# A change to a kernel

A Trainium2 kernel in raw Bass. Each change is traced through the code before it is run; then its result is given, and at the end why.

## The inputs

From the reference program:

~~~python
D_MODEL = 2048
BATCH = 1
SEQ = 128
DEPTH = 1
DEC_BATCH = 1
DEC_SEQ = 256
PAST_LEN = 128
GRID_W = 64
D_MIX = D_MODEL
GLA_WIDTH = D_MIX // 2
GLA_HEADS = 4
GLA_DV = GLA_WIDTH // GLA_HEADS
GLA_DK = GLA_DV // 2
GLA_KDIM = GLA_HEADS * GLA_DK
GLA_RANK = 16
GLA_TAU = 16.0
GLA_CHUNK = 64
HY_WIDTH = D_MIX - GLA_WIDTH
HY_ORDER = 2
HY_SHORT = 3
HY_BANDS = 16
HY_PE_DIM = 1 + 2 * HY_BANDS
HY_FILTER_HIDDEN = 64
HY_TARGET = 1e-2
HY_FAST_PCT = 0.3
HY_SLOW_PCT = 1.5
N_GROUPS = 4
EXP_PER_GROUP = 4
N_EXPERTS = N_GROUPS * EXP_PER_GROUP
TOP_K_IN_GROUP = 2
D_EXPERT = D_MODEL // 4
N_IN_COLS = 2 * GLA_KDIM + 2 * GLA_WIDTH + 2 * GLA_RANK + (HY_ORDER + 1) * HY_WIDTH
EPS = 1e-6
kernel_name = 'hybrid_gla_hyena_hmoe_diffusion_step'
~~~

The reference program's inputs, by name, type and shape:

~~~text
x_prompt: float32 [1, 128, 2048]
x_sample: float32 [1, 256, 2048]
c: float32 [1, 2048]
state_gla_fwd: float32 [1, 1, 4, 128, 256]
state_gla_bwd: float32 [1, 1, 4, 128, 256]
c_ctx: float32 [2048]
w_ada: float32 [1, 2048, 12288]
b_ada: float32 [1, 12288]
g_pre_mix: float32 [1, 2048]
g_post_mix: float32 [1, 2048]
g_pre_ffn: float32 [1, 2048]
g_post_ffn: float32 [1, 2048]
w_in: float32 [1, 2048, 6176]
w_dec_f: float32 [1, 16, 512]
b_dec_f: float32 [1, 512]
w_dec_b: float32 [1, 16, 512]
b_dec_b: float32 [1, 512]
g_gla: float32 [1, 256]
hy_conv_w: float32 [1, 3, 3072]
hy_conv_b: float32 [1, 3072]
hy_w1: float32 [1, 33, 64]
hy_b1: float32 [1, 64]
hy_w2: float32 [1, 64, 64]
hy_b2: float32 [1, 64]
hy_w3: float32 [1, 64, 4096]
hy_freq: float32 [1, 64]
hy_bias: float32 [1, 2, 1024]
g_hy: float32 [1, 1024]
w_out: float32 [1, 2048, 2048]
w_router_grp: float32 [1, 2048, 4]
b_router_grp: float32 [1, 4]
w_router_exp: float32 [1, 2048, 16]
b_router_exp: float32 [1, 16]
w_exp_gate: float32 [1, 16, 2048, 512]
w_exp_up: float32 [1, 16, 2048, 512]
w_exp_down: float32 [1, 16, 512, 2048]
~~~

## The kernel

This version passes the check below. Parts that the changes do not touch are left out, as marked.

~~~python
import math
from contextlib import ExitStack
import numpy as np
import concourse.bass as bass
from concourse import mybir
F32 = mybir.dt.float32
I32 = mybir.dt.int32
ALU = mybir.AluOpType
ACT = mybir.ActivationFunctionType
AX = mybir.AxisListType
P = 128
D = 2048
KT = D // P
SEQ, DEC = 128, 256
NT = (SEQ + DEC) // P
TOK = NT * P
COND = [0, 1, 1]
HEADS, DK, DV, CHUNK = 4, 128, 256, 64
NCH = TOK // CHUNK
RANK = 16
TAU = 16.0
HYW = 1024
HALF = HYW // 2
BANDS, HID = 16, 64
PE_DIM = 1 + 2 * BANDS
NG, EPG = 4, 4
NE = NG * EPG
DE = 512
EPS = 1e-6
NCOL = 512
COL_Q, COL_K, COL_V, COL_G = 0, 512, 1024, 2048
COL_LR, COL_HY = 3072, 3104
SLOT = 4096
RING = 3
BLK = 64
MAXB = NE + (2 * TOK - 2) // BLK
# ... lines 37 to 47 left out
    ident = np.eye(P, dtype=np.float32)
# ... lines 49 to 56 left out
    rows = np.concatenate([np.arange(BLK) - BLK, BLK * np.arange(MAXB + 2), BLK * np.arange(TOK // BLK) + 0.5,
                           np.full(MAXB + 1, TOK / P)])
# ... lines 59 to 65 left out
    base = np.concatenate([ident, tri, sel.reshape(P, 2 * P), total, np.tile(rows, (P, 1)), tokens, lower, shifts], 1).astype(np.float32)
# ... lines 67 to 87 left out
    return dict(k_base=base, k_masks=masks, k_dft=dft.astype(np.float32).reshape(P, -1), k_pe=pe, k_decay=decay)
N_ROWS = BLK + MAXB + 2 + TOK // BLK + MAXB + 1
# ... lines 90 to 92 left out
    def op(self, ins, sem=None):
        sem = self.step if sem is None else sem
        ins.then_inc(sem, 1)
        self.n[sem.name] = self.n.get(sem.name, 0) + 1
        self.last = (sem, self.n[sem.name])
    def sync(self):
        self.e.wait_ge(*self.last)
ARENA = 26624
MIX = 6144
AT_ARENA = RING * SLOT
AT_HT = AT_ARENA + ARENA
AT_MOD = AT_HT + KT * TOK
AT_GAIN = AT_MOD + 6 * NCOL
MEM = AT_GAIN + 4 * NCOL
MOE_SLOTS = [0, SLOT, 2 * SLOT, 20480, 30720, 12288, 16384, 34816, 38912]
LOADS_A_EXPERT = 6
def build(nc, T):
    ctx = ExitStack()
    with ctx:
# ... lines 112 to 114 left out
        def S(name):
            if name not in sems:
                sems[name] = ctx.enter_context(nc.semaphore(name))
            return sems[name]
# ... lines 119 to 121 left out
        hT = mem[:, AT_HT:AT_MOD].rearrange("p (k t) -> p k t", k=KT)
        mod = mem[:, AT_MOD:AT_GAIN].rearrange("p (q n) -> p q n", q=6)
        gain = mem[:, AT_GAIN:MEM].rearrange("p (q n) -> p q n", q=4)
        base = sb("base", [P, 4 * P + 32 + N_ROWS + NT + 1 + 32])
        colQ = sb("colQ", [P, 4, 2])
# ... lines 127 to 129 left out
        sT = sb("sT", [P, KT, 32])
        modT = sb("modT", [P, 2, 2, KT])
        colA = sb("colA", [P, 50])
        colB = sb("colB", [P, 96])
# ... lines 134 to 141 left out
        ident, tri = base[:, 0:P], base[:, P:2 * P]
# ... lines 143 to 151 left out
        shift_rows = base[:, at_row + N_ROWS + NT + 1:at_row + N_ROWS + NT + 33]
        ps = ctx.enter_context(nc.psum_tensor("ps", [P, 8, NCOL], F32))
# ... lines 154 to 162 left out
        x_sb = region(2 * MIX, NT, D)
        y_sb = region(3 * MIX, NT, D)
        h_tm = region(0, NT, D)
        w1s = region(24576, HID, rows=PE_DIM)
        w2s = region(24640, 2 * HID, rows=HID)
        pe_sb = region(24768, TOK, rows=PE_DIM)
        ftmp = region(23552, 2, TOK)
        rowsA = region(25856, P, rows=50)
# ... lines 171 to 173 left out
        wlr = region(21504, KT, 2 * RANK)
        wdec = region(22016, 2, NCOL)
        lrT = region(23040, TOK)
# ... lines 177 to 199 left out
        def at(start, *shape, rows=P):
# ... lines 201 to 207 stand in the diff
        rt_at = [AT_GAIN + 544]
# ... lines 209 to 244 left out
        y_dram = nc.dram_tensor("y_slots", [Y_ROWS + 1, D], F32).ap()
        gate_dram = nc.dram_tensor("gate_rows", [2, D], F32).ap()
        prompt_gate = nc.dram_tensor("prompt_gate", [1, D], F32).ap()
        x_rows = [T["x_prompt"][0], T["x_sample"][0, 0:P], T["x_sample"][0, P:2 * P]]
        out_rows = [T["y_prompt"][0], T["y_sample"][0, 0:P], T["y_sample"][0, P:2 * P]]
        uses, used = {}, {b: [] for b in range(8)}
# ... lines 251 to 253 left out
        def wait_read(eng, reader, key):
            eng.wait_ge(S(f"free_{reader}{uses[key][0]}"), nth_read(reader, key))
        def take(pe, bank, key, readers=("dve",)):
            assert key not in uses, key
            if used[bank]:
                for r in uses[used[bank][-1]][1]:
                    wait_read(pe, r, used[bank][-1])
            uses[key] = (bank, readers, len(used[bank]) + 1)
            used[bank].append(key)
        def filled(key):
            return S(f"full{uses[key][0]}")
        def read(eng, key):
            bank, _, nth = uses[key]
            eng.wait_ge(S(f"full{bank}"), nth)
            return bank
        def freed(reader, key):
            return S(f"free_{reader}{uses[key][0]}")
        loads, released = [], []
        def slot_view(slot):
# ... lines 273 to 279 stand in the diff
            return slot_view(slot).rearrange("p (k n) -> p k n", k=8)
        def slot_done(ins, key=None):
            if key is None:
                n = 1 + sum(s is S("ring_used") for s, _ in released)
                ins.then_inc(S("ring_used"), 1)
                released.append((S("ring_used"), n))
            else:
                ins.then_inc(filled(key), 1)
                released.append((filled(key), uses[key][2]))
        def w_block(w, row0, col0):
            return w[row0:row0 + 8 * P, col0:col0 + NCOL].rearrange("(k p) n -> p k n", p=P)
        w_ada, w_in, w_out = T["w_ada"][0], T["w_in"][0], T["w_out"][0]
# ... lines 292 to 308 stand in the diff
        def piece_src(n):
            q, a, b = chunk_place(n // PIECES)
            rows = n % PIECES * 2 * P
            cols = q * D + 2 * a * NCOL
            return w_ada[rows:rows + 2 * P, cols:cols + 2 * NCOL].rearrange("(k p) (j c) -> p k j c", p=P, c=NCOL)[
                :, :, :, b * 256:(b + 1) * 256]
# ... lines 315 to 322 stand in the diff
        def chunk_key(m):
# ... lines 324 to 328 left out
        def _(pe):
            mm, tr = nc.tensor.matmul, nc.tensor.transpose
# ... lines 331 to 334 left out
            def ada_sum(m):
                q, a, b = chunk_place(m)
                key, bank = chunk_key(m), 7
                take(pe, bank, key)
                pe.wait_ge(S("chunk_ready"), m + 1)
                for c in range(2):
                    for j in range(2):
                        r = 32 * (2 * a + j)
                        mi = mm(ps[r:r + 32, bank, b * 256:(b + 1) * 256], one_col[:, c, :],
# ... lines 344 to 364 stand in the diff
                        pe.wait_ge(S("h_scaled"), kt + 1)
# ... lines 366 to 416 stand in the diff
                j = k % 4
# ... lines 418 to 423 stand in the diff
                v = next_slot(pe, w_block(w, kh * 8 * P, col0))
                for m_ in range(n):
# ... lines 426 to 435 stand in the diff
                        else:
                            m = mm(ps[:, banks[m_], :], hT[:, kk, m_ * P:(m_ + 1) * P], v[:, k, :],
                                   start=(kk == 0), stop=(kk == KT - 1))
                        if k == 7 and (m_ < n - 1 or kh == 0):
                            if kh == 1:
                                m.then_inc(filled(bk), 1)
                            if m_ == n - 1:
                                slot_done(m)
                        elif k == 7:
                            slot_done(m, bk)
                        if (m_ * 8 + k + 1) % n == 0:
                            next(head, None)
                    next(turn, None)
                if (key, kh) in ADA_SUMS:
                    ada_sum(ADA_SUMS[key, kh])
# ... lines 451 to 478 stand in the diff
                pe.wait_ge(S("ks_ready"), d + 1)
                for t in range(NT):
# ... lines 481 to 483 left out
                    m.then_inc(filled(f"ks{d}{t}"), 1)
# ... lines 485 to 530 left out
            def hy_turn(hb, part, banks=(2, 3, 2), chunk=None):
                for t in range(NT):
                    if t == 0:
                        wait_read(pe, "dve", f"hy{hb}{part}_3")
                    key, bank = f"zx{hb}{part}{t}", banks[t]
                    toks = slice(0, SEQ) if t == 0 else slice(SEQ + t - 1, TOK, 2)
                    take(pe, bank, key, ("act",))
                    for m_ in range(4):
                        m = tr(ps[:, bank, m_ * P:(m_ + 1) * P], hyT[:, m_, toks], ident)
                    m.then_inc(filled(key), 1)
                    if t == NT - 1 and chunk is not None:
                        ada_sum(chunk)
                    yield
# ... lines 544 to 589 left out
            for hb, part, ho in HYENA_BLOCKS:
# ... lines 591 to 596 left out
                if (hb, part) == (0, 1):
                    head = gla_head(3)
                    next(head)
                    project_half(*where, 0, both, head=head, turn=hy_turn(0, 0, (7, 7, 7)))
# ... lines 601 to 607 stand in the diff
                    conv_back(ho - 1)
# ... lines 609 to 637 left out
# ... lines 638 to 644 stand in the diff
                for g in range(4):
# ... lines 646 to 649 left out
                    for i in range(4):
                        kt = 4 * g + i
# ... lines 652 to 667 left out
            def out_last(t, kh):
# ... lines 669 to 676 left out
                if t < NT - 1 and kh == 1:
                    m.then_inc(filled(key), 1)
                elif t == NT - 1:
# ... lines 680 to 685 stand in the diff
# ... lines 686 to 836 left out
# ... lines 837 to 848 stand in the diff
                pieces[0] += 1
                if n < 4:
                    sp.wait_ge(*released[max(i for i in range(KT) if loads[i][0] == 2)])
                else:
                    sp.wait_ge(S("piece_used"), n - 3)
# ... lines 854 to 856 left out
            for i, (slot, src) in enumerate(loads):
                before = [n for n in range(i) if loads[n][0] == slot]
                if before:
                    sp.wait_ge(*released[before[-1]])
                v = slot_view(slot)
# ... lines 862 to 869 stand in the diff
# ... lines 870 to 916 left out
        def _(pool):
# ... lines 918 to 933 left out
            for c in range(2):
                pool.dma_start(mod[c:P:32, :, :], bias).then_inc(S("in_rows"), 16)
            for i, name in enumerate(("g_pre_mix", "g_post_mix", "g_pre_ffn", "g_post_ffn")):
# ... lines 937 to 943 stand in the diff
            for j in range(4):
                r = 32 * j
                pool.dma_start(wdec[r:r + RANK, 0, :], T["w_dec_f"][0]).then_inc(S("in_dec"), 16)
                pool.dma_start(wdec[r + RANK:r + 2 * RANK, 1, :], T["w_dec_b"][0]).then_inc(S("in_dec"), 16)
            pool.dma_start(masks[:, :, :], T["k_masks"]).then_inc(S("in_masks"), 16)
# ... lines 949 to 975 left out
            for hb in range(2):
                for o in range(2):
                    ho = 2 * hb + o
                    cols = slice(hb * HALF, (hb + 1) * HALF)
                    if ho > 0:
                        pool.wait_ge(S("taps_read"), ho)
                        load_w3(hb, o)
                        if ho == 2:
# ... lines 984 to 990 stand in the diff
            wait_read(pool, "dve", "c32")
            for t in range(NT):
                pool.dma_start(x_sb[:, t, :], x_rows[t]).then_inc(S("in_x_again"), 16)
            pool.wait_ge(S("gate_rows"), 32)
            wait_read(pool, "act", "yT17")
# ... lines 996 to 1004 stand in the diff
            pool.dma_start(wr[:, :, 0:NG], wrg.rearrange("(k p) n -> p k n", p=P)).then_inc(S("in_router"), 16)
# ... lines 1006 to 1011 stand in the diff
# ... lines 1012 to 1047 left out
        def _(act):
            a = Engine(act, S("act_step"))
# ... lines 1050 to 1061 stand in the diff
            for dst, src in ((w1s, T["hy_w1"][0]), (w2s[:, 0:HID], T["hy_w2"][0]), (w2s[:, HID:2 * HID], T["hy_w2"][0]),
# ... lines 1063 to 1073 left out
            def roots(col, n, width):
# ... lines 1075 to 1092 stand in the diff
                b = read(act, key)
# ... lines 1094 to 1113 stand in the diff
            for d in range(2):
# ... lines 1115 to 1320 left out
        def _(dve):
# ... lines 1322 to 1328 left out
                v.sync()
# ... lines 1330 to 1337 stand in the diff
                v.op(ve.tensor_scalar(u, ps[0:n_rows, b, 0:TOK], fcol[0:n_rows, bcol:bcol + 1], fcol[0:n_rows, 2:3],
# ... lines 1339 to 1349 left out
                v.op(ve.tensor_scalar(u, u, PI_SAFE, -PI_SAFE, ALU.min, ALU.max), S("sin_arg"))
            def mod_chunk(m):
                if m == 0:
                    dve.wait_ge(S("in_rows"), 16 * 10)
                b = read(dve, chunk_key(m))
                q, a, h = chunk_place(m)
                r, cols = slice(64 * a, 64 * a + 64), slice(256 * h, 256 * h + 256)
                v.op(ve.tensor_tensor(mod[r, q, cols], mod[r, q, cols], ps[r, b, cols], ALU.add),
# ... lines 1358 to 1371 stand in the diff
                    v.op(ve.tensor_tensor(mod[:, q, :], mod[:, q, :], g, ALU.mult), S("mod_ready"))
            def ada_steps():
                for m in range(CHUNKS):
                    before = [i for i in range(m) if SUMS_AT[i] == SUMS_AT[m]]
                    if before:
                        bank, _, nth = uses[chunk_key(before[-1])]
# ... lines 1378 to 1396 left out
            ada = ada_steps()
# ... lines 1398 to 1425 stand in the diff
                 freed("dve", "modT0"))
            v.sync()
            for kt in range(KT):
                if kt in (0, 8):
                    dve.wait_ge(S("q_read"), kt // 8 + 1)
                if kt == 12:
                    dve.wait_ge(filled("q_3"), uses["q_3"][2])
# ... lines 1433 to 1439 stand in the diff
                    wait_read(dve, "act", f"la{d}{h}")
# ... lines 1441 to 1446 left out
            for d in range(2):
# ... lines 1448 to 1452 left out
                    v.op(ve.tensor_tensor_scan(Bb[d][:, h, s], reset[:, :], Pb[d][:, h, s], 0.0, ALU.mult, ALU.add))
# ... lines 1454 to 1460 stand in the diff
            for d in range(2):
# ... lines 1462 to 1464 left out
                v.op(ve.scalar_tensor_tensor(out=Pb[d], in0=qf, scalar=DK ** -0.5, in1=Pb[d], op0=ALU.mult,
# ... lines 1466 to 1484 stand in the diff
                        dve.wait_ge(S("state_out"), 32 * h)
# ... lines 1486 to 1509 left out
            def meanwhile(h, event):
                if h == 2:
                    run(1)
# ... lines 1513 to 1519 stand in the diff
                meanwhile(h, 4)
# ... lines 1521 to 1588 left out
            def long_conv(ho):
# ... lines 1590 to 1610 left out
                    v.op(ve.tensor_tensor(Yb[:, 2 + i, :], plus, minus, ALU.add), S("Y_ready"))
# ... lines 1612 to 1632 stand in the diff
            run(2)
            short_conv(0, 1, 1)
            inverse_roots(8, NT * HEADS)
            for t in range(NT):
# ... lines 1637 to 1653 stand in the diff
                    short_conv(hb, part, m_)
# ... lines 1655 to 1659 left out
# ... lines 1660 to 1666 stand in the diff
                    b = read(dve, f"h2T{t}{g}")
                    for i in range(4):
                        kt = 4 * g + i
# ... lines 1670 to 1706 left out
            run(16)
# ... lines 1708 to 1725 stand in the diff
            b = read(dve, "router")
# ... lines 1727 to 1886 left out
    T = {name: nc.dram_tensor("in_" + name, a.shape, mybir.dt.from_np(a.dtype), kind="ExternalInput").ap()
         for name, a in arrays.items()}
    for name, shape in _OUTS:
        T[name] = nc.dram_tensor("out_" + name, shape, F32, kind="ExternalOutput").ap()
# ... lines 1891 to 1893 left out
~~~

## The check

Each version is built for the chip and then run in the instruction-level simulator with its race detector on. The run must end, and the outputs must be finite and agree with the reference within bounds. A version can fail by a data race, a semaphore race, a deadlock, NaN or inf, wrong values, a read of memory that it has not written, or a refusal by the build. The simulator fills memory that was never written with NaN and refuses most reads of bytes that still belong to an earlier tile.

## Change 1, to the kernel above

~~~diff
--- before.py
+++ after.py
@@ -201,7 +201,7 @@
             v = mem[0:rows, start:start + int(np.prod(shape))]
             names = "abc"[:len(shape)]
             return v.rearrange(f"p ({' '.join(names)}) -> p {' '.join(names)}", **dict(zip(names, shape)))
-        wq = [at(AT_ARENA + 2 * MIX + 1024, 8, NCOL), at(AT_ARENA, 8, NCOL)]
+        wq = [at(AT_ARENA + MIX, 8, NCOL), at(AT_ARENA + 2 * MIX + 1024, 8, NCOL)]
         q_shift = at(AT_ARENA + 1536, NCOL)
         wr = at(AT_GAIN, KT, 32)
         br = mem[:, AT_GAIN + 512:AT_GAIN + 512 + NG + NE]
@@ -273,7 +273,7 @@
             return ring_mem[:, SLOT * slot:SLOT * (slot + 1)]
         def next_slot(pe, src):
             i = len(loads)
-            slot = i % RING if i < 8 else i % 2
+            slot = i % RING if i < KT else (i - KT + 1) % 2
             nth = 1 + sum(n == slot for n, _ in loads)
             loads.append((slot, src))
             pe.wait_ge(S(f"ring{slot}"), 16 * nth)
@@ -292,17 +292,14 @@
         SCAN = [[(0, None, 0), (1, 0, 1), (2, 2, 3), (3, 3, 4), (4, 4, 5)],
                 [(1, None, 0), (0, 0, 1), (5, 2, 3), (4, 3, 4), (3, 4, 5)]]
         STATE_IN = [{1: 0, 2: 2, 3: 3, 4: 4, 5: 5}, {0: 0, 5: 2, 4: 3, 3: 4, 2: 5}]
-        ADA_KEYS = ["ada0", "ada1"]
-        ADA_BANKS = [6, 7]
         SHIFT, SCALE = 0, 1
-        Q_LOAD_AFTER = {8: 0, 11: 1}
+        Q_LOAD_AFTER = {3: 0, 7: 1}
         CHUNKS, PIECES = 16, 8
-        ADA_SUMS = {("k", 0): 0, ("k", 1): 1, ("v0", 1): 2, ("v1", 0): 3, ("v1", 1): 4, ("g0", 0): 5, ("g0", 1): 6,
-                    ("g1", 0): 7, ("hy00", 0): 8, ("hy00", 1): 9, ("hy01", 1): 10, ("hy10", 0): 12,
-                    ("wo1", 0): 13, ("wo2", 0): 14, ("wo2", 1): 15}
-        PIECES_AFTER = {9: 2, 10: 1, 11: 1, 12: 1, 13: 1, 14: 1, 15: 1, 16: 4, 17: 3, 18: 6, 19: 4, 20: 7, 21: 7, 22: 8,
-                        23: 9, 24: 8, 25: 6, 26: 5, 27: 6, 28: 4, 29: 7, 30: 4, 31: 8, 32: 2, 34: 2, 36: 2, 38: 2,
-                        39: 4, 41: 4, 42: 6, 43: 2}
+        ADA_SUMS = {("v0", 0): 0, ("v0", 1): 1, ("v1", 0): 2, ("v1", 1): 3, ("g0", 0): 4, ("g0", 1): 5, ("g1", 1): 6,
+                    ("hy00", 1): 7, ("hy01", 1): 8, ("hy11", 0): 10, ("wo1", 0): 11, ("wo1", 1): 12, ("wo2", 0): 13,
+                    ("wo2", 1): 14}
+        PIECES_AFTER = {16: 4, 17: 1, 18: 3, 19: 5, 20: 7, 21: 8, 22: 9, 23: 9, 24: 8, 25: 5, 26: 4, 27: 6, 28: 4,
+                        29: 6, 30: 4, 31: 8, 32: 2, 34: 2, 36: 2, 38: 2, 39: 6, 40: 4, 41: 6, 42: 5, 43: 5, 44: 3}
         assert sum(PIECES_AFTER.values()) == CHUNKS * PIECES
         def chunk_place(m):
             return 2 + m // 4, m // 2 % 2, m % 2
@@ -315,8 +312,9 @@
         def piece_view(n):
             at_ = 2 * SLOT + n % 4 * (SLOT // 4)
             return mem[:, at_:at_ + SLOT // 4].rearrange("p (k n) -> p k n", k=2)
-        SUMS_AT = [{0: AT_ARENA + 3 * MIX, 1: AT_ARENA + 2 * MIX, 3: AT_ARENA, 5: AT_ARENA + 1536, 7: AT_ARENA, 8: AT_ARENA + 1536,
-                    10: AT_ARENA + 1536, 14: AT_ARENA + MIX}.get(m, AT_MOD) for m in range(CHUNKS)]
+        SUMS_AT = [{1: AT_ARENA + 2 * MIX, 3: AT_ARENA, 5: AT_ARENA + 1536, 7: AT_ARENA, 8: AT_ARENA + 1536,
+                    10: AT_ARENA + 21504, 12: AT_ARENA + MIX, 14: AT_ARENA + MIX + 1024}.get(m, AT_MOD)
+                   for m in range(CHUNKS)]
         def chunk_sums(m):
             at_ = SUMS_AT[m]
             return mem[:, at_:at_ + 2 * NCOL].rearrange("p (c n) -> p c n", c=2)
@@ -344,21 +342,44 @@
                                 chunk_sums(m)[:, c, j * 256:(j + 1) * 256], start=(c == 0), stop=(c == 1),
                                 skip_group_check=True)
                 mi.then_inc(filled(key), 1)
-            def ada_step(q, a):
-                w = next_slot(pe, w_ada[2 * a * P:2 * (a + 1) * P, q * D:(q + 1) * D].rearrange("(k p) n -> p k n", p=P))
-                bank, key = ADA_BANKS[q], ADA_KEYS[q]
+            def scale_step(h, r):
+                cols = SCALE * D + 2 * h * NCOL
+                w = next_slot(pe, w_ada[4 * r * P:4 * (r + 1) * P, cols:cols + 2 * NCOL].rearrange("(k p) n -> p k n", p=P))
+                if r == 0:
+                    take(pe, 7 - h, f"scale{h}")
+                for kk in range(4):
+                    k = 4 * r + kk
+                    for jj in range(2):
+                        j = 2 * h + jj
+                        m = mm(ps[32 * j:32 * j + 32, 7 - h, :], sT[:, k, :], w[:, 2 * kk + jj, :], start=(k == 0),
+                               stop=(k == KT - 1), skip_group_check=True)
+                slot_done(m, f"scale{h}" if r == 3 else None)
+            def shift_step(a):
+                w = next_slot(pe, w_ada[2 * a * P:2 * (a + 1) * P, SHIFT * D:(SHIFT + 1) * D].rearrange("(k p) n -> p k n", p=P))
                 if a == 0:
-                    take(pe, bank, key)
+                    take(pe, 7, "shift")
                 for k in (2 * a, 2 * a + 1):
                     for j in range(4):
-                        m = mm(ps[32 * j:32 * j + 32, bank, :], sT[:, k, :], w[:, 4 * (k % 2) + j, :], start=(k == 0),
+                        m = mm(ps[32 * j:32 * j + 32, 7, :], sT[:, k, :], w[:, 4 * (k % 2) + j, :], start=(k == 0),
                                stop=(k == KT - 1), skip_group_check=True)
-                slot_done(m, key if k == KT - 1 else None)
+                slot_done(m, "shift" if k == KT - 1 else None)
             def x_turn(kt):
                 take(pe, kt % 2, f"xT{kt}", ("act",))
                 for t in range(NT):
                     m = tr(ps[:, kt % 2, t * P:(t + 1) * P], h_tm[:, t, kt * P:(kt + 1) * P], ident)
                 m.then_inc(filled(f"xT{kt}"), 1)
+            def mod_columns(q, bank):
+                take(pe, bank, f"modT{q}")
+                for m_ in range(4):
+                    m = tr(ps[:, bank, m_ * P:(m_ + 1) * P], mod[:, q, m_ * P:(m_ + 1) * P], ident)
+                m.then_inc(filled(f"modT{q}"), 1)
+            def scale_columns(h):
+                rows = slice(64 * h, 64 * h + 64)
+                pe.wait_ge(S("scale_rows"), h + 1)
+                take(pe, 5, f"scaleT{h}")
+                for m_ in range(4):
+                    m = tr(ps[:, 5, m_ * 64:(m_ + 1) * 64], mod[rows, SCALE, m_ * P:(m_ + 1) * P], ident[rows, rows])
+                m.then_inc(filled(f"scaleT{h}"), 1)
             def q_products(m_, kts):
                 for kt in kts:
                     if m_ == 0:
@@ -366,51 +387,48 @@
                     m = mm(ps[:, m_, 0:TOK], wq[kt // 8][:, kt % 8, m_ * P:(m_ + 1) * P], hT[:, kt, :],
                            start=(kt == 0), stop=(kt == KT - 1))
                 return m
-            def mod_columns(q, bank):
-                take(pe, bank, f"modT{q}")
-                for m_ in range(4):
-                    m = tr(ps[:, bank, m_ * P:(m_ + 1) * P], mod[:, q, m_ * P:(m_ + 1) * P], ident)
-                m.then_inc(filled(f"modT{q}"), 1)
             pe.wait_ge(S("sT_ready"), 2)
-            ada_step(SCALE, 0)
+            scale_step(0, 0)
+            scale_step(0, 1)
             pe.wait_ge(S("in_rowsB"), 32)
             take(pe, 4, "colB")
             tr(ps[:, 4, 0:96], rowsB, ident[0:96, 0:96]).then_inc(filled("colB"), 1)
-            for a in (1, 2, 3):
-                ada_step(SCALE, a)
             pe.wait_ge(S("in_mlp"), 16 * 9)
-            take(pe, 4, "hid1")
-            mm(ps[0:HID, 4, 0:TOK], w1s, pe_sb, start=True, stop=True).then_inc(filled("hid1"), 1)
+            take(pe, 3, "hid1")
+            mm(ps[0:HID, 3, 0:TOK], w1s, pe_sb, start=True, stop=True).then_inc(filled("hid1"), 1)
             pe.wait_ge(S("x_scaled"), NT)
-            for a in (4, 5, 6, 7):
-                ada_step(SCALE, a)
-                for kt in range(4 * (a - 4), 4 * (a - 3)):
-                    x_turn(kt)
-            pe.wait_ge(S("mod_ready"), 1)
-            mod_columns(SCALE, 5)
+            for kt in range(KT):
+                x_turn(kt)
+                if kt in (4, 9):
+                    scale_step(0, 2 + kt // 9)
+            scale_columns(0)
             pe.wait_ge(S("hid_ready"), 1)
-            take(pe, 4, "hid2")
-            mm(ps[:, 4, 0:TOK], w2s, ftmp[0:HID, 1, :], start=True, stop=True).then_inc(filled("hid2"), 1)
-            ada_step(SHIFT, 0)
+            take(pe, 3, "hid2")
+            mm(ps[:, 3, 0:TOK], w2s, ftmp[0:HID, 1, :], start=True, stop=True).then_inc(filled("hid2"), 1)
             pe.wait_ge(S("in_q0"), 16)
             for m_ in range(4):
                 take(pe, m_, f"q_{m_}", ("act",))
                 m = q_products(m_, range(8))
-                if m_ == 3:
-                    m.then_inc(S("q_read"), 1)
-                ada_step(SHIFT, m_ + 1)
-            ada_step(SHIFT, 5)
+                scale_step(1, m_)
+            m.then_inc(S("q_read"), 1)
+            shift_step(0)
+            scale_columns(1)
+            shift_step(1)
             pe.wait_ge(S("in_q1"), 16)
             for m_ in range(4):
                 m = q_products(m_, range(8, 12))
+                if m_ % 2 == 1:
+                    shift_step(2 + m_ // 2)
             m.then_inc(S("q_read"), 1)
-            ada_step(SHIFT, 6)
-            ada_step(SHIFT, 7)
-            for m_ in range(4):
-                if m_ == 2:
-                    wait_read(pe, "dve", ADA_KEYS[SHIFT])
-                    mod_columns(SHIFT, 5)
+            for m_ in range(2):
                 q_products(m_, range(12, KT)).then_inc(filled(f"q_{m_}"), 1)
+                shift_step(4 + m_)
+            shift_step(6)
+            shift_step(7)
+            q_products(2, range(12, KT)).then_inc(filled("q_2"), 1)
+            wait_read(pe, "dve", "shift")
+            mod_columns(SHIFT, 5)
+            q_products(3, range(12, KT)).then_inc(filled("q_3"), 1)
             wait_read(pe, "dve", "modT0")
             take(pe, 6, "qshift", ("act",))
             for k in range(KT):
@@ -418,6 +436,13 @@
                 m = mm(ps[32 * j:32 * j + 32, 6, :], sT[:, k, :], wq[k // 8][:, k % 8, :], start=(k < 4),
                        stop=(k >= KT - 4), skip_group_check=True)
             m.then_inc(filled("qshift"), 1)
+            def q_shift_columns():
+                wait_read(pe, "act", "qshift")
+                take(pe, 6, "colQ", ("act",))
+                for m_ in range(4):
+                    m = mm(ps[:, 6, m_ * 32:m_ * 32 + 32], q_shift[:, m_ * P:(m_ + 1) * P], shift_rows, start=True,
+                           stop=True, skip_group_check=True)
+                m.then_inc(filled("colQ"), 1)
             def project_half(key, kind, w, col0, kh, readers=("act",), between=None, banks=(0, 1, 2, 3),
                              head=iter(()), turn=iter(())):
                 n = 4 if kind == "fm" else NT
@@ -426,10 +451,12 @@
                     bk = f"{key}_{m_}"
                     if kh == 0:
                         take(pe, banks[m_], bk, readers)
-                    if m_ == 2 and between:
+                    if m_ == (1 if key == "k" else 2) and between:
                         between()
                     for k in range(8):
                         kk = kh * 8 + k
+                        if key == "k" and m_ == 0:
+                            pe.wait_ge(S("h_shifted"), kk + 1)
                         if kind == "fm":
                             m = mm(ps[:, banks[m_], 0:TOK], v[:, k, m_ * P:(m_ + 1) * P], hT[:, kk, :],
                                    start=(kk == 0), stop=(kk == KT - 1))
@@ -451,28 +478,26 @@
             def project(key, kind, w, col0, readers=("act",), banks=(0, 1, 2, 3)):
                 for kh in range(2):
                     project_half(key, kind, w, col0, kh, readers, None, banks)
-            pe.wait_ge(S("h_shifted"), KT)
+            where_k = ("k", "fm", w_in, COL_K)
+            project_half(*where_k, 0, between=q_shift_columns, banks=(4, 5, 7, 0))
             pe.wait_ge(S("in_lr"), 16)
-            take(pe, 4, "lr", ("act",))
+            take(pe, 3, "lr", ("act",))
             for k in range(KT):
                 j = k % 4
-                m = mm(ps[32 * j:32 * j + 32, 4, 0:TOK], wlr[:, k, :], hT[:, k, :], start=(k < 4), stop=(k >= KT - 4),
+                m = mm(ps[32 * j:32 * j + 32, 3, 0:TOK], wlr[:, k, :], hT[:, k, :], start=(k < 4), stop=(k >= KT - 4),
                        skip_group_check=True)
             m.then_inc(filled("lr"), 1)
-            wait_read(pe, "act", "qshift")
-            take(pe, 6, "colQ", ("act",))
-            for m_ in range(4):
-                m = mm(ps[:, 6, m_ * 32:m_ * 32 + 32], q_shift[:, m_ * P:(m_ + 1) * P], shift_rows, start=True, stop=True,
-                       skip_group_check=True)
-            m.then_inc(filled("colQ"), 1)
-            wait_read(pe, "act", "lr")
-            pe.wait_ge(S("in_dec"), 128)
-            for d in range(2):
-                for h in range(HEADS):
-                    take(pe, 4 + h % 2, f"la{d}{h}", ("act", "dve"))
-                    mm(ps[:, 4 + h % 2, 0:TOK], wdec[:, d, h * DK:(h + 1) * DK], lrT,
-                       start=True, stop=True).then_inc(filled(f"la{d}{h}"), 1)
-            project("k", "fm", w_in, COL_K)
+            def decay_products():
+                wait_read(pe, "act", "lr")
+                pe.wait_ge(S("in_dec"), 128)
+                for d in range(2):
+                    for h in range(HEADS):
+                        take(pe, 1 + h % 2, f"la{d}{h}", ("act", "dve"))
+                        mm(ps[:, 1 + h % 2, 0:TOK], wdec[:, d, h * DK:(h + 1) * DK], lrT,
+                           start=True, stop=True).then_inc(filled(f"la{d}{h}"), 1)
+                        if h % 2 == 1:
+                            yield
+            project_half(*where_k, 1, banks=(4, 5, 7, 0), turn=decay_products())
             project("v0", "tm", w_in, COL_V)
             project("v1", "tm", w_in, COL_V + NCOL)
             for d in range(2):
@@ -601,7 +626,7 @@
                     project_half(*where, 1, both)
                     continue
                 if ho == 0:
-                    project_half(*where, 0, both, turn=hy_turn(0, 1, (7, 7, 7), 11))
+                    project_half(*where, 0, both, turn=hy_turn(0, 1, (7, 7, 7), 9))
                 else:
                     project_half(*where, 0, both)
                 if ho > 0:
@@ -638,7 +663,7 @@
             out_half(1, 1)
             out_half(2, 0)
             out_half(2, 1)
-            pe.wait_ge(S("mod_ready"), 3)
+            pe.wait_ge(S("mod_ready"), 2)
             mod_columns(4, 6)
             def turn_h2(t):
                 pe.wait_ge(S("x2_scaled"), t + 1)
@@ -680,6 +705,7 @@
                     slot_done(m, key if kh == 1 else None)
             out_last(0, 0)
             out_last(0, 1)
+            ada_sum(15)
             out_last(1, 0)
             out_last(1, 1)
             turn_h2(0)
@@ -837,12 +863,19 @@
             kept_rows(ORDER[2], 4)
         @block.sync
         def _(sp):
+            def small_loads():
+                sp.dma_start(rowsA[0:16, :], T["c_ctx"].rearrange("(k p) -> k p", p=P)).then_inc(S("in_rowsA"), 16)
+                sp.dma_start(rowsA[16:32, :], T["c"][0].rearrange("(k p) -> k p", p=P)).then_inc(S("in_rowsA"), 16)
+                sp.dma_start(rowsA[32:40, :], T["g_hy"][0].rearrange("(k p) -> k p", p=P)).then_inc(S("in_rowsA"), 16)
+                sp.dma_start(rowsA[40:42, :], T["g_gla"][0].rearrange("(k p) -> k p", p=P)).then_inc(S("in_rowsA"), 16)
+                sp.dma_start(rowsA[42:46, :], T["b_dec_f"][0].rearrange("(k p) -> k p", p=P)).then_inc(S("in_rowsA"), 16)
+                sp.dma_start(rowsA[46:50, :], T["b_dec_b"][0].rearrange("(k p) -> k p", p=P)).then_inc(S("in_rowsA"), 16)
+                sp.dma_start(base[:, :], T["k_base"]).then_inc(S("in_base"), 16)
             def load_q(kh):
-                if kh == 0:
+                if kh == 1:
                     sp.wait_ge(S("x_scaled"), NT)
-                else:
-                    sp.wait_ge(filled(f"xT{KT - 1}"), uses[f"xT{KT - 1}"][2])
                 sp.dma_start(wq[kh], w_block(w_in, kh * 8 * P, COL_Q)).then_inc(S(f"in_q{kh}"), 16)
+            small_loads()
             pieces = [0]
             def load_piece():
                 n = pieces[0]
@@ -862,8 +895,6 @@
                 if len(src.shape) == 3:
                     v = v.rearrange("p (k n) -> p k n", k=src.shape[1])
                 sp.dma_start(v, src).then_inc(S(f"ring{slot}"), 16)
-                if i == 0:
-                    sp.dma_start(base[:, :], T["k_base"]).then_inc(S("in_base"), 16)
                 if i in Q_LOAD_AFTER:
                     load_q(Q_LOAD_AFTER[i])
                 for _ in range(PIECES_AFTER.get(i, 0)):
@@ -937,7 +968,7 @@
                 for c in range(2):
                     pool.dma_start(gain[c:P:32, i, :], T[name].rearrange("a (j n) -> (a j) n", j=4)
                                    ).then_inc(S("in_rows"), 16)
-            pool.wait_ge(S("h_scaled"), 1)
+            pool.wait_ge(S("h_scaled"), 9)
             pool.dma_start(wlr, w_in[:, COL_LR:COL_LR + 2 * RANK].rearrange("(k p) n -> p k n", p=P)
                            ).then_inc(S("in_lr"), 16)
             pool.wait_ge(S("wdec_zero"), 1)
@@ -984,7 +1015,7 @@
                             pool.dma_start(decay, T["k_decay"][:, :, cols]).then_inc(S("in_decay"), 16)
                         pool.wait_ge(S("G_done"), ho)
                     pool.dma_start(biasr, T["hy_bias"][0, o:o + 1, cols].broadcast_to([P, HALF])).then_inc(S("in_bias"), 16)
-            pool.wait_ge(S("mod_ready"), 2)
+            pool.wait_ge(S("mod_ready"), 1)
             for c in range(2):
                 pool.dma_start(gate_dram[c].rearrange("(j n) -> j n", j=4), mod[c:P:32, 2, :]
                                ).then_inc(S("gate_rows"), 16)
@@ -996,9 +1027,6 @@
             for t in range(NT):
                 pool.dma_start(y_sb[:, t, :], gate_dram[COND[t]:COND[t] + 1, :].broadcast_to([P, D])
                                ).then_inc(S("in_gate"), 16)
-            pool.wait_ge(S("mod_ready"), 4)
-            pool.dma_start(prompt_gate.rearrange("o (j n) -> (o j) n", j=4), mod[0:P:32, 5, :]
-                           ).then_inc(S("prompt_gate_row"), 16)
             g.op(nc.gpsimd.memset(wr, 0.0))
             g.sync()
             wrg, wre = T["w_router_grp"][0], T["w_router_exp"][0]
@@ -1006,6 +1034,9 @@
             pool.dma_start(wr[:, :, NG:NG + NE], wre.rearrange("(k p) n -> p k n", p=P)).then_inc(S("in_router"), 16)
             pool.dma_start(br[:, 0:NG], T["b_router_grp"].broadcast_to([P, NG])).then_inc(S("in_router"), 16)
             pool.dma_start(br[:, NG:NG + NE], T["b_router_exp"].broadcast_to([P, NE])).then_inc(S("in_router"), 16)
+            pool.wait_ge(S("mod_ready"), 3)
+            pool.dma_start(prompt_gate.rearrange("o (j n) -> (o j) n", j=4), mod[0:P:32, 5, :]
+                           ).then_inc(S("prompt_gate_row"), 16)
             pool.wait_ge(S("h_stored"), 16 * NT)
             pool.wait_ge(S("tables_ready"), 1)
             wait_read(pool, "dve", "index")
@@ -1050,12 +1081,8 @@
             A = nc.scalar.activation
             def load(dst, src, sem):
                 act.dma_start(dst, src).then_inc(S(sem), 16)
-            for rows, src in ((slice(0, 16), T["c_ctx"]), (slice(16, 32), T["c"][0]), (slice(32, 40), T["g_hy"][0]),
-                              (slice(40, 42), T["g_gla"][0]), (slice(42, 46), T["b_dec_f"][0]),
-                              (slice(46, 50), T["b_dec_b"][0])):
-                load(rowsA[rows, :], src.rearrange("(k p) -> k p", p=P), "in_rowsA")
             for t in range(NT):
-                load(x_sb[:, t, :], x_rows[t], "in_x")
+                load(x_sb[:, t, :], x_rows[t], f"in_x{t}")
             load(rowsB[0:72, :], T["hy_conv_w"][0].rearrange("j (m p) -> (j m) p", p=P), "in_rowsB")
             load(rowsB[72:96, :], T["hy_conv_b"][0].rearrange("(m p) -> m p", p=P), "in_rowsB")
             b2, freq = T["hy_b2"].rearrange("a h -> h a"), T["hy_freq"].rearrange("a h -> h a")
@@ -1075,18 +1102,17 @@
                 a.sync()
                 s = stat[:, col:col + n]
                 a.op(A(s, s, ACT.Sqrt, bias=stat[:, 62:63], scale=1.0 / width), S("rms"))
-            act.wait_ge(S("in_x"), 16 * NT)
             for t in range(NT):
+                act.wait_ge(S(f"in_x{t}"), 16)
                 squares(x_sb[:, t, :], h_tm[:, t, :], t)
             act.wait_ge(S("eps_ready"), 1)
             roots(0, NT, D)
-            act.wait_ge(S("sin_arg"), 1)
-            a.op(A(ftmp[0:HID, 1, :], ftmp[0:HID, 0, :], ACT.Sin), S("hid_ready"))
-            def h_columns(name):
-                for kt in range(KT):
-                    b = read(act, f"{name}{kt}")
-                    a.op(A(hT[:, kt, :], ps[:, b, 0:TOK], ACT.Copy), freed("act", f"{name}{kt}"))
-            h_columns("xT")
+            for kt in range(KT):
+                b = read(act, f"xT{kt}")
+                a.op(A(hT[:, kt, :], ps[:, b, 0:TOK], ACT.Copy), freed("act", f"xT{kt}"))
+                if kt == 9:
+                    act.wait_ge(S("sin_arg"), 1)
+                    a.op(A(ftmp[0:HID, 1, :], ftmp[0:HID, 0, :], ACT.Sin), S("hid_ready"))
             act.wait_ge(S("sin_arg"), 2)
             a.op(A(hdn[:, :], ftmp[:, 0, :], ACT.Sin), S("hdn_ready"))
             def copy_out(key, dst, func=ACT.Copy):
@@ -1094,20 +1120,18 @@
                 n = dst.shape[-1]
                 a.op(A(dst, ps[:, b, 0:n], func), freed("act", key))
             copy_out("qshift", q_shift)
-            copy_out("lr", lrT)
             b = read(act, "colQ")
             a.op(A(colQ[:, :, :], ps[:, b, 0:4 * 32].rearrange("p (m n) -> p m n", n=32)[:, :, 0:2], ACT.Copy),
                  freed("act", "colQ"))
             a.sync()
-            def q_out(m_):
+            for m_ in range(4):
                 b = read(act, f"q_{m_}")
                 for c, toks in ((0, slice(0, SEQ)), (1, slice(SEQ, TOK))):
                     a.op(A(qf[:, m_, toks], ps[:, b, toks], ACT.Identity, bias=colQ[:, m_, c:c + 1]),
                          freed("act", f"q_{m_}") if c == 1 else None)
+            copy_out("lr", lrT)
             for d in range(2):
                 for h in range(HEADS):
-                    if h % 2 == 0:
-                        q_out(2 * d + h // 2)
                     b = read(act, f"la{d}{h}")
                     a.op(A(Tb[d][:, h, :], ps[:, b, 0:TOK], ACT.Abs, bias=colA[:, 42 + 4 * d + h:43 + 4 * d + h]),
                          freed("act", f"la{d}{h}"))
@@ -1330,8 +1354,6 @@
             v.op(ve.memset(stat[:, 62:63], EPS), S("eps_ready"))
             b = read(dve, "colA")
             v.op(ve.tensor_copy(colA[:, :], ps[:, b, 0:50]), freed("dve", "colA"))
-            b = read(dve, "colB")
-            v.op(ve.tensor_copy(colB[:, :], ps[:, b, 0:96]), freed("dve", "colB"))
             def sine_argument(key, bcol, n_rows):
                 b = read(dve, key)
                 u, n = ftmp[0:n_rows, 0, :], ftmp[0:n_rows, 1, :]
@@ -1358,14 +1380,9 @@
                      freed("dve", chunk_key(m)))
             def mod_row(q):
                 dve.wait_ge(S("in_rows"), 16 * 10)
-                if q < 2:
-                    b = read(dve, ADA_KEYS[q])
-                    v.op(ve.tensor_tensor(mod[:, q, :], mod[:, q, :], ps[:, b, :], ALU.add), freed("dve", ADA_KEYS[q]))
-                if q % 3 == 0:
-                    return
-                v.sync()
-                g = gain[:, {1: 0, 2: 1, 4: 2, 5: 3}[q], :]
-                if q % 3 == 1:
+                v.sync()
+                g = gain[:, {2: 1, 4: 2, 5: 3}[q], :]
+                if q == 4:
                     v.op(ve.scalar_tensor_tensor(out=mod[:, q, :], in0=mod[:, q, :], scalar=1.0, in1=g, op0=ALU.add,
                                                  op1=ALU.mult), S("mod_ready"))
                 else:
@@ -1398,28 +1415,43 @@
             def run(n):
                 for _ in range(n):
                     next(ada)
+            def mod_columns(q, i):
+                b = read(dve, f"modT{q}")
+                v.op(ve.tensor_copy(modT[:, i, :, :].rearrange("p c (j m) -> p c j m", j=4),
+                                    ps[:, b, :].rearrange("p (m j r) -> p r j m", m=4, j=4)[:, 0:2, :, :]),
+                     freed("dve", f"modT{q}"))
+            both = ((0, slice(0, SEQ)), (1, slice(SEQ, TOK)))
+            def scale_tokens(h):
+                rows = slice(64 * h, 64 * h + 64)
+                b = read(dve, f"scale{h}")
+                v.op(ve.tensor_tensor(mod[rows, SCALE, :], mod[rows, SCALE, :], ps[rows, b, :], ALU.add),
+                     freed("dve", f"scale{h}"))
+                v.sync()
+                v.op(ve.scalar_tensor_tensor(out=mod[rows, SCALE, :], in0=mod[rows, SCALE, :], scalar=1.0,
+                                             in1=gain[rows, 0, :], op0=ALU.add, op1=ALU.mult), S("scale_rows"))
+                b = read(dve, f"scaleT{h}")
+                v.op(ve.tensor_copy(modT[:, 1, :, 8 * h:8 * h + 8].rearrange("p c (j m) -> p c j m", j=2),
+                                    ps[:, b, 0:256].rearrange("p (m j r) -> p r j m", m=4, j=2)[:, 0:2, :, :]),
+                     freed("dve", f"scaleT{h}"))
+                v.sync()
+                for kt in range(8 * h, 8 * h + 8):
+                    wait_read(dve, "act", f"xT{kt}")
+                    for c, toks in both:
+                        v.op(ve.tensor_scalar(hT[:, kt, toks], hT[:, kt, toks], modT[:, 1, c, kt:kt + 1], None, ALU.mult),
+                             S("h_scaled") if c == 1 else None)
             inverse_roots(0, NT)
             for t in range(NT):
                 v.op(ve.tensor_scalar(h_tm[:, t, :], x_sb[:, t, :], stat[:, t:t + 1], None, ALU.mult), S("x_scaled"))
             dve.wait_ge(S("in_mlp"), 16 * 9)
             sine_argument("hid1", 0, HID)
-            def mod_columns(q, i):
-                b = read(dve, f"modT{q}")
-                v.op(ve.tensor_copy(modT[:, i, :, :].rearrange("p c (j m) -> p c j m", j=4),
-                                    ps[:, b, :].rearrange("p (m j r) -> p r j m", m=4, j=4)[:, 0:2, :, :]),
-                     freed("dve", f"modT{q}"))
-            mod_row(SCALE)
-            mod_columns(SCALE, 1)
-            v.sync()
-            both = ((0, slice(0, SEQ)), (1, slice(SEQ, TOK)))
-            for kt in range(KT):
-                wait_read(dve, "act", f"xT{kt}")
-                for c, toks in both:
-                    v.op(ve.tensor_scalar(hT[:, kt, toks], hT[:, kt, toks], modT[:, 1, c, kt:kt + 1], None, ALU.mult),
-                         S("h_scaled") if c == 1 else None)
+            b = read(dve, "colB")
+            v.op(ve.tensor_copy(colB[:, :], ps[:, b, 0:96]), freed("dve", "colB"))
+            dve.wait_ge(S("in_rows"), 16 * 10)
+            scale_tokens(0)
             sine_argument("hid2", 1, P)
-            run(14)
-            mod_row(SHIFT)
+            scale_tokens(1)
+            b = read(dve, "shift")
+            v.op(ve.tensor_tensor(mod[:, SHIFT, :], mod[:, SHIFT, :], ps[:, b, :], ALU.add), freed("dve", "shift"))
             b = read(dve, "modT0")
             v.op(ve.tensor_copy(sT[:, :, 2:4].rearrange("p (j m) c -> p c j m", j=4),
                                 ps[:, b, :].rearrange("p (m j r) -> p r j m", m=4, j=4)[:, 0:2, :, :]),
@@ -1433,7 +1465,6 @@
                 for c, toks in both:
                     v.op(ve.tensor_scalar(hT[:, kt, toks], hT[:, kt, toks], sT[:, kt, 2 + c:3 + c], None, ALU.add),
                          S("h_shifted") if c == 1 else None)
-            run(4)
             for d in range(2):
                 for h in range(HEADS):
                     b = read(dve, f"la{d}{h}")
@@ -1454,7 +1485,6 @@
                 v.sync()
                 last = chunks(Bb[d])[:, :, LAST[d]:LAST[d] + 1].to_broadcast([P, HEADS * NCH, CHUNK])
                 v.op(ve.tensor_tensor(chunks(Tb[d]), last, chunks(Bb[d]), ALU.subtract), S("decay_sums"))
-            mod_chunk(0)
             run(14)
             wait_read(dve, "act", "q_3")
             wait_read(dve, "act", "k_3")
@@ -1466,19 +1496,19 @@
                                              op1=ALU.mult))
                 v.op(ve.tensor_tensor(Bb[d], kf, Bb[d], ALU.mult))
                 v.op(ve.tensor_tensor(Tb[d], kf, Tb[d], ALU.mult), S("ks_ready"))
+            run(20)
+            mod_chunk(0)
             mod_chunk(1)
-            run(20)
+            run(16)
             mod_chunk(2)
             run(16)
             mod_chunk(3)
             mod_row(2)
+            run(20)
+            mod_chunk(4)
             run(16)
-            mod_chunk(4)
-            run(20)
             mod_chunk(5)
-            run(16)
-            mod_chunk(6)
-            run(6)
+            run(4)
             def state_updates(h):
                 for i in range(5):
                     if i == 1 and h > 0:
@@ -1513,7 +1543,7 @@
                     if event % 2 == 1:
                         short_conv(0, 0, event // 2)
                 else:
-                    run((2, 2, 2, 2, 1, 1, 2, 2)[event])
+                    run((2, 1, 2, 1, 1, 1, 2, 2)[event])
             def gla_head(h):
                 state_updates(h)
                 mask_scores(h, 0)
@@ -1612,21 +1642,18 @@
                 for i, (plus, minus) in enumerate(((temps[0], temps[4]), (temps[2], temps[1]))):
                     v.op(ve.tensor_tensor(Yb[:, 4 + i, :], plus, minus, ALU.subtract), S("Y_ready"))
             def gate_conv(ho):
-                if ho == 1:
-                    dve.wait_ge(S("state_out"), 32 * HEADS)
                 for t in range(NT):
                     b = read(dve, f"c{ho}{t}")
                     dst = zx[:, 0, t, :] if ho % 2 == 0 else z2[:, t, ho // 2, :]
                     v.op(ve.tensor_tensor(dst, ps[:, b, :], zx[:, 1 + ho % 2, t, :], ALU.mult), freed("dve", f"c{ho}{t}"))
             dve.wait_ge(S("in_masks"), 16)
             wait_read(dve, "act", "g0_2")
-            mod_chunk(7)
             gla_head(0)
+            mod_chunk(6)
             gla_head(1)
-            mod_chunk(8)
             wait_read(dve, "act", "g1_2")
             gla_head(2)
-            mod_chunk(9)
+            mod_chunk(7)
             gla_head(3)
             run(3)
             short_conv(0, 1, 0)
@@ -1637,17 +1664,18 @@
                 for h in range(HEADS):
                     o, c = gtm[:, t, h * DV:(h + 1) * DV], 8 + t * HEADS + h
                     v.op(ve.tensor_scalar(o, o, stat[:, c:c + 1], None, ALU.mult), S("ygla_ready"))
-            mod_chunk(10)
+            mod_chunk(8)
             short_conv(0, 1, 2)
             short_conv(0, 1, 3)
+            dve.wait_ge(S("state_out"), 32 * HEADS)
             run(7)
-            mod_chunk(11)
+            mod_chunk(9)
             run(8)
             for hb, part, ho in HYENA_BLOCKS[2:]:
                 if ho > 0:
                     long_conv(ho - 1)
-                    if ho == 2:
-                        mod_chunk(12)
+                    if ho == 1:
+                        mod_chunk(10)
                     gate_conv(ho - 1)
                 filter_sums(ho, lambda: run(4))
                 for m_ in range(4):
@@ -1660,7 +1688,8 @@
             for t in range(NT):
                 z = z2[:, t, :, :].rearrange("p a b -> p (a b)")
                 v.op(ve.tensor_scalar(z, z, stat[:, 20 + t:21 + t], None, ALU.mult), S("yhy_ready"))
-            mod_chunk(13)
+            run(10)
+            mod_chunk(11)
             mod_columns(3, 0)
             def h_columns2(t, groups=(1, 3)):
                 for g in groups:
@@ -1708,18 +1737,24 @@
             dve.wait_ge(S("in_gate"), 16 * NT)
             for nb in range(4):
                 if nb == 1:
-                    for _ in ada:
-                        pass
+                    run(16)
+                    mod_chunk(12)
+                if nb == 2:
+                    mod_chunk(13)
+                    run(6)
                 if nb == 3:
                     mod_chunk(14)
-                    mod_chunk(15)
                     mod_columns(4, 1)
-                    mod_row(5)
                 for t in range(NT):
                     weigh_rows(nb, t)
+                    if nb == 2 and t < 2:
+                        run(5)
                     if nb == 3:
                         v.sync()
                         norm_tile(t)
+                        if t == 0:
+                            mod_chunk(15)
+                            mod_row(5)
             h_columns2(2)
             for i in range(4):
                 v.op(ve.memset(r_pri[:, :, i:i + 1], float(4 - i)))
~~~

### Trace

1. Hunks in order.
 - `wq` moves to AT_ARENA+MIX and +2*MIX+1024.
 - Ring rotation changes to `i % RING if i < KT else (i - KT + 1) % 2`.
 - `Q_LOAD_AFTER`, `ADA_SUMS`, `PIECES_AFTER` and `SUMS_AT` change.
 - PE: `ada_step` becomes `scale_step` (banks 7, 6) and `shift_step` (bank 7). `scale_columns` uses bank 5, hid1/hid2 bank 3, k banks 4,5,7,0, lr bank 3, la banks 1,2. Chunk sums are renumbered.
 - SP: `small_loads` comes first, and `load_q` loses one wait.
 - Pool: `h_scaled` 9, `mod_ready` thresholds down by one, `prompt_gate` moved later.
 - ACT: `in_x{t}`, Sin after xT9, q before lr.
 - DVE: `scale_tokens`, new run counts, `state_out` wait moved.

2. Loads. Scale takes 0-7, shift 8-15, k 16,17, v0 18,19, v1 20,21, g0 22,23, g1 24,25, hyena 26-37, output 38-45. Load 14 is the last on slot 2, load 15 sits on slot 0 and load 16 on slot 1. The first piece waits on `released[max(i for i in range(KT) if loads[i][0] == 2)]`, which is load 14, so slot 2 is free when pieces enter it. Pieces begin after load 16.

3. Piece total: 4,5,8,13,20,28,37,46,54,59 through load 25; 63,69,73,79,83,91 through 31; 93,95,97,99 through 38; 105,109,115,120,125,128. This meets `CHUNKS * PIECES` = 128.

4. Can wq overwrite live bytes? wq[0] occupies arena 6144..10240. `h_tm` ends at 6144 and `x_sb` starts at 12288, so no wait is needed against either. wq[1] is 13312..17408, inside `x_sb`. `sp.wait_ge(S("x_scaled"), NT)` covers the last DVE read, and ACT's squares precede those via rms. `q_shift` at 1536..2048 is in `h_tm`, written by ACT after qshift, which follows all xT transposes on PE.

5. PSUM in `scale_step`. Half h writes quadrants 2h and 2h+1 of bank 7-h, with start only at k==0 for each quadrant. The PSUM page of the Trainium skill makes the zero region bank × quadrant, so j=0 and j=1 do not clear each other. DVE reads only `ps[rows, b, :]` with rows 64h..64h+63, all written.

6. `scale_columns` transposes [64,128] with `ident[rows, rows]` into 64 columns at m_*64, 256 in total. The read "(m j r)" with m=4, j=2, r=32 gives 256 and fills `modT[..., 8h:8h+8]`. The `scale_rows` wait orders the DVE write before PE. The `v.sync()` after the `modT` copy orders the scalar reads.

7. Early deadlock check.
 - DVE: x_scaled, hid1, colB, scale 0, hid2, scale 1. PE: colB, hid1, xT with scale loads 2 and 3, columns 0, hid2, q, scale 1, shift 0, columns 1.
 - ACT's wait for `sin_arg` 1 follows xT9, and DVE's hid1 needs nothing from later xT.
 - Bank 3's q_3 waits for the hid2 read, which needs `scale_tokens(0)`, whose inputs PE issued earlier.
 - `h_scaled` 8 is met by half 0, and 9..16 by half 1 after columns 1. No cycle.

8. k phase. Bank 0 is taken at m_=3 and waits for ACT's q_0 read. That read needs colQ, supplied by `between` at m_==1. lr in bank 3 waits for q_3, and ACT reads all q before lr. `decay_products` yields four times and `turn` advances four times, so all eight la products issue. `h_shifted` kk+1 is awaited at m_=0 for each kk, covering later m_. Every wait has a producer.

9. Pieces against loads. Chunk 0 (0-7) is available after load 18. Chunk 1 (to 15) needs load 20, which waits for load 18's release inside v0 half 0. Chunk 2 (to 23) needs load 21, waiting on load 19. Chunk 4 (to 39) needs load 23, waiting on 21. Chunk 14 (to 119) needs load 42, waiting on 40. Chunk 15 (to 127) needs load 44, waiting on 42, released before sum 13. No SP cycle appears.

10. DVE run counts. Taking two steps a piece (the body is left out), chunk m is ready at 16(m+1). Runs reach 38 before `mod_chunk(0)` and `(1)`, 54 before 2, 70 before 3, 90 before 4, 106 before 5, then 110. Heads add 12, 12, 8, 12 if all eight events occur: 122 before chunk 6 (needs 112), 142 before 7 (128), 159 before 8 (144), 166 before 9 (160). Eight more give 174, and chunk 10 needs 176 from the ho=0 filter callbacks.

11. Could `run` exhaust the generator, now that `for _ in ada` is gone? After the Hyena loop the runs are 8, 10, 16, 16, 6, 10 = 66. A 256-step total needs 16 from the callbacks, four calls. The number of calls is left out, so neither shortage nor excess can be shown.

12. Sum 6 follows g1 half 1, and its DVE read follows head 0 and precedes head 1. Sum 7 follows hy00 half 1 and is read after head 2. Sum 10 is in hy11 half 0 and is read at ho==1 after `long_conv(0)`. The block order is left out, so this matches only if hy11 is block ho=1. Sum 15 follows out_last(0,1), which supplies `weigh_rows(3, 0)`. `mod_chunk(14)` precedes that and frees bank 7, and `mod_chunk(15)` comes after t==0.

13. Pool. `mod_ready` is now raised by rows 2, 4, 5, giving 1, 2, 3, and each threshold matches. `memset(wr)` covers gain row 0, last read by scale, and br covers the start of row 1, read before `mod_ready` 1. gain row 3 is untouched by these.

14. Sum buffers. Chunk 0 reuses mod rows 0 and 1 after modT0 was read. Chunk 1 at 12288..13312 stops at wq[1]. Chunk 10 at 21504..22528 covers old wlr and part of wdec, both consumed. The `state_out` wait now precedes the run that crosses step 160, where chunk 10 begins. Chunk 12 at MIX begins at step 192, just after the Hyena loop. What occupies MIX then is left out.

15. Weighing. No printed line shows a fault, and bank, semaphore and piece counts agree. The riskiest new accesses are chunk 12 at MIX, and chunk 10 at 21504, which `dve.wait_ge(S("state_out"), 32 * HEADS)` closes. Residual risk is a race in the arena or an exhausted step generator. The forecast is a pass.

Verdict before the run: it passes the check (chance of passing: 74 in 100).

### Result

The version failed with a data race.

~~~text
RaceCondition: Single-core race (core 0)
READ(s_mem) without proper synchronization with prior op WRITE(s_mem) which is DVE instruction #76, but this READ is only synchronized with DVE instructions through #75.
Prior Instruction I-6097 : DVE TensorScalarPtr wait:S[q_read]>=2 out=[dt.float32@s_mem_set+41984:[[50176, 128], [1, 128]]] in=[dt.float32@s_mem_set+41984:[[50176, 128], [1, 128]], dt.float32@s_sT_set+258:[[512, 128], [1, 1]]] op0=AluOpType.add reverse0=False op1=AluOpType.bypass reverse1=False apply_transpose=False is_tensor_scalar_addr=False is_scalar_tensor_tensor=False is_tensor_tensor_scan=False negate_second_output=False  update:S[dve_step]++1
Current Instruction I-453 :  PE Matmult out=[dt.float32@ps_set+1536:[[4096, 32], [1, 384]]] in=[dt.float32@s_mem_set+41984:[[50176, 128], [1, 384]], dt.float32@s_mem_set+34048:[[50176, 128], [1, 32]]] start_tensor_calc=False stop_tensor_calc=False tile_size=(128, 32) tile_position=(0, 0) 
~~~

## Trying a fix

The message says that the PE matmul I-453 reads `mem` at +41984 while it is ordered only behind DVE instruction #75, and DVE instruction #76 wrote that place. AT_HT is 12288 + 26624 = 38912, and 3072 / 384 = 8, so both touch `hT[:, 8, :]`. The output at 1536 is bank 3 and the other operand at 34048 is in `wlr`: this is the `lr` product with k = 8. The change removed `pe.wait_ge(S("h_shifted"), KT)` and put `lr` after k half 0, whose waits end at kk + 1 = 8. The `lr` loop reads all 16 blocks; the waits for 9 to 16 come only in half 1. A wait for k + 1 inside the `lr` loop orders each read and keeps the overlap the change wants. The printed `q_products` and k loops have such waits.

~~~diff
--- before.py
+++ after.py
@@ -485,4 +485,5 @@
             for k in range(KT):
                 j = k % 4
+                pe.wait_ge(S("h_shifted"), k + 1)
                 m = mm(ps[32 * j:32 * j + 32, 3, 0:TOK], wlr[:, k, :], hT[:, k, :], start=(k < 4), stop=(k >= KT - 4),
                        skip_group_check=True)
~~~

Each `lr` matmul now starts after the DVE shift of its own block, both token ranges included, since the c == 1 operation raises `h_shifted` after the c == 0 one. The DVE loop waits only for `q_read` and `q_3`, which PE has already raised, so no deadlock is expected. What remains is a fault that this race hid later: the step count of `ada`, or chunk 10 or 12 on arena space whose users are left out. Chance of passing: 77 in 100.

The patched version passed the check.

The run confirms the missing order on `hT` for the `lr` product; the patched version was not run on a chip. The patch cures the fault: each of the 16 matmuls waits for its own block, and nothing the change set out to do is undone. It gives up only the unordered start of the last eight. In half 1 the k waits are now already met at `m_ == 0`, which is harmless. No other printed place needs the same mend.

## Why change 1 failed

The rule is from the overview page of the Trainium skill: the engines run independently and are ordered only by semaphores. Before the change, `pe.wait_ge(S("h_shifted"), KT)` stood ahead of `lr` and of every k product, so all 16 shifts were done. The waits left in front of `lr`, `in_lr` and ACT's read of `q_3` before bank 3 is taken, order none of the later shifts. A chip could therefore multiply unshifted or half-shifted rows when DVE lags (not run).

The trace in hindsight. Step 8 went wrong by what it left out. It says "`h_shifted` kk+1 is awaited at m_=0 for each kk, covering later m_" and then "Every wait has a producer". It looked only at the k products, and checked waits for producers but not reads for waits: the `lr` loop, which the diff places between the halves, reads blocks that only half 1 waits for. Step 1 also omitted the deleted `h_shifted` wait from its list of touched waits.

Step 15's claim that semaphore counts agree is false for this reason, as is "No printed line shows a fault". The piece totals in step 3 recount correctly, and neither they nor the run counts in step 10 bear on the failure. The residual risks that step 15 named, an arena race or an exhausted step generator, did not show: the patched version passed with those parts unchanged.

To carry over. When one full wait is replaced by waits for single blocks, list every reader of the buffer that the full wait covered, and compare the semaphore value already awaited at each with the highest block it reads. A reader placed between the two halves of a split loop is easily missed.
